# A change to a kernel

A Trainium2 kernel in raw Bass. Each change is traced through the code before it is run; then its result is given, and at the end why.

## The inputs

From the reference program:

~~~python
D_MODEL = 1024
BATCH = 1
SEQ = 256
DEPTH = 1
ATT_HEADS = 8
ATT_KV_HEADS = 2
ATT_HEAD_DIM = 64
ATT_GROUP = ATT_HEADS // ATT_KV_HEADS
WINDOW = 128
ATT_BLOCK = 128
RET_HEADS = 4
RET_KEY_DIM = 128
RET_VAL_DIM = 256
RET_CHUNK = 128
D_FF = -(-8 * D_MODEL // (3 * 256)) * 256
EPS = 1e-6
ATT_Q_W = ATT_HEADS * ATT_HEAD_DIM
ATT_KV_W = ATT_KV_HEADS * ATT_HEAD_DIM
RET_QK_W = RET_HEADS * RET_KEY_DIM
RET_V_W = RET_HEADS * RET_VAL_DIM
IN_WIDTHS = (ATT_Q_W, ATT_KV_W, ATT_KV_W, RET_QK_W, RET_QK_W, RET_V_W, RET_V_W, D_MODEL, D_MODEL)
D_IN = sum(IN_WIDTHS)
CHUNK = 64
MIX_A_WIDTH = D_MODEL // 2
MIX_B_WIDTH = D_MODEL - MIX_A_WIDTH
A_GROUPS = 8
A_GROUP_DIM = MIX_A_WIDTH // A_GROUPS
A_BLOCK = 128
B_HEADS = 8
B_HEAD_DIM = MIX_B_WIDTH // B_HEADS
B_LEFT_CHUNKS = 8
B_BAND = (B_LEFT_CHUNKS + 1) * CHUNK
REL_CLIP = 128
PEER_HEADS = 8
PEER_NKEYS = 128
PEER_EXPERTS = PEER_NKEYS * PEER_NKEYS
PEER_QDIM = 256
PEER_HALF = PEER_QDIM // 2
PEER_TOPK = 16
def setup_inputs(seed=0):
    out = dict(first_inputs(seed))
    for name, value in second_inputs(seed + 1).items():
        if name != "x":
            out[name + "_2"] = value
    return out
def setup_inputs(seed=0):
    import zlib
    import numpy as np
    out = dict(_drawn_inputs(seed))
    spreads = {}
    factors = {'norm_mix': 3.041,
     'att_sinks': 9.862,
     'ret_gn_gain': 6.869,
     'norm_ffn': 3.694,
     'ln_mix_g_2': 3.991,
     'gmlp_norm_g_2': 20.04,
     'q_norm_g_2': 8.0,
     'k_norm_g_2': 8.0,
     'rel_bias_2': 22.477,
     'ln_ffn_g_2': 64.0,
     'gmlp_b_s_2': 3.485}
    for name, (base, spread) in spreads.items():
        noise = np.random.default_rng([zlib.crc32(name.encode()), seed]).standard_normal(out[name].shape)
        drawn = base * np.exp(spread * noise) if base else spread * noise
        out[name] = __import__('jax').numpy.asarray(drawn.astype(out[name].dtype))
    for name, factor in factors.items():
        out[name] = (out[name] * factor).astype(out[name].dtype)
    return out
~~~

## The kernel

This version passes the check below. Parts that the changes do not touch are left out, as marked.

~~~python
import math
from contextlib import ExitStack
# ... lines 3 to 9 stand in the diff
    f32, f32r, u32 = mybir.dt.float32, mybir.dt.float32r, mybir.dt.uint32
    ALU, ACT, AX = mybir.AluOpType, mybir.ActivationFunctionType, mybir.AxisListType
    ds = bass.ds
    P = 128
    S, D = x.shape[1], x.shape[2]
    TB = S // P
    KD = D // P
    EPS = 1e-6
    MASKED = -1e30
# ... lines 19 to 21 left out
    FF = w_gate.shape[2]
    IN2 = w_in_2.shape[2]
    HALF = D // 2
# ... lines 25 to 27 left out
    CHUNK = 512
    AQ, AK, AV, RQ, RKO, RVO = 0, 512, 640, 768, 1280, 1792
    RG, GA, GR = 2816, 3840, 4864
    IN1 = w_in.shape[2]
# ... lines 32 to 39 left out
        at, first = 0, {}
# ... lines 41 to 51 left out
                     ("norm4_00", 1), ("norm4_10", 1), ("mixed_11", 1), ("norm4_01", 1), ("norm4_11", 1))
    MM = numbered(("s_att", 6), ("ret_s", 4), ("o_att", 2), ("ret_state", 2), ("ret_o", 4),
                  ("s_band", 6), ("o_band_0", 1), ("gate", 2), ("o_band_1", 1), ("first_s", 1), ("second_s", 1), ("s_0_1", 1),
                  ("s_1", 2), ("s_2", 2), ("s_3", 2))
    RS = numbered(("norm1", 1), ("ret", 1), ("norm2", 2), ("final", 2), ("band", 1), ("gate", 1), ("norm4", 2))
    NORM = numbered(("norm2", 1), ("norm3", 1), ("norm4", 1))
    HEAD_Q = CHUNK // 2
    M_SECOND = C_OUT2 + 1
    FILLED_FIRST, FILLED_SECOND = C_OUT2 + 3, C_OUT2 + 4
# ... lines 61 to 72 stand in the diff
            return ctx.enter_context(nc.sbuf_tensor(name, shape, dt))
        def sem(name):
            return ctx.enter_context(nc.semaphore(name))
        RAW, BIG, ARENA = 4 * 2048, TB * IN1 + 512, 12288
        AT_RAW = 0
        AT_BIG = AT_RAW + RAW
        AT_ARENA = AT_BIG + BIG
        AT_SPARE = AT_ARENA + ARENA
        SLAB = AT_SPARE + 2 * D
        slab_at = nc.sbuf_base + (-nc.sbuf_base) % 32
        ctx.enter_context(nc.sbuf_tensor("slab", [P, SLAB], f32))
# ... lines 84 to 90 stand in the diff
        uv_at = [AT_BIG + 2 * D * i for i in range(4)] + [AT_ARENA + 8192, AT_SPARE, AT_BIG + 10240, AT_ARENA + 2048]
        uv_ring = [at(f"uv_ring{i}", uv_at[i], [P, 2 * D]) for i in range(RING)]
        proj = at("proj", AT_BIG, [P, TB, IN1])
        proj2 = at("proj2", AT_BIG, [P, TB, IN2])
        ffn_row = at("ffn_row", AT_BIG + 2048, [P, D])
        mix2_row = at("mix2_row", AT_BIG + 3072, [P, D])
        rel_toep = at("rel_toep", AT_BIG + TB * IN2, [P, HEADS, 256])
        final_row = at("final_row", AT_BIG + 7168, [P, D])
        peer_row = at("peer_row", AT_BIG + 10240, [P, D])
# ... lines 100 to 103 left out
        qT = at("qT", AT_ARENA + 6144, [HD, HEADS, S])
        kT = at("kT", AT_ARENA + 8192, [HD, KV_HEADS, S])
        ret_qk = at("ret_qk", AT_ARENA + 8704, [P, RH, 2, S])
        attT = [at("attT_hi", AT_ARENA + 10752, [P, 4, S], f32r), at("attT_lo", AT_ARENA, [P, 4, S], f32r)]
        ret_s = xn[:, 0, :].rearrange("p (h c i) -> p h c i", h=RH, c=TB)
        state = xn[:, 1, :].rearrange("p (h v) -> p h v", h=RH)
        ffT = [at("ffT_hi", AT_ARENA, [P, 22, S], f32r), at("ffT_lo", AT_ARENA + 22 * S, [P, 22, S], f32r)]
        ff_rows = xn[:, 0, :].rearrange("p (a b n) -> p a b n", a=2, b=TB)
        ff_silu = xn[:, 1, :].rearrange("p (a b n) -> p a b n", a=2, b=TB)
        kT2 = at("kT2", AT_ARENA + 8192, [HD, HEADS, S])
        sq = at("sq", AT_ARENA + 10240, [P, D])
        qp = at("qp", AT_ARENA, [P, TB, CHUNK])
        qpT = at("qpT", AT_ARENA + 1024, [P, 4, S])
        out2_split = [[at(f"out2_{name}{q}", place, [P, 1024], f32r) for q, place in enumerate(places)] for name, places in (
            ("hi", (AT_BIG + 5120, AT_BIG + 6144, AT_BIG + 7168, AT_SPARE)),
            ("lo", (AT_ARENA + 8192, AT_ARENA + 9216, AT_SPARE + 1024, AT_ARENA)))]
        first_split = [[at(f"first_{name}{q}", place, [P, 2, HEAD_Q], f32r) for q, place in enumerate(places)] for name, places in (
            ("hi", [AT_ARENA + 6144 + 512 * q for q in range(4)]),
            ("lo", (AT_ARENA + 3072, AT_ARENA + 3584, AT_BIG + 11264, AT_BIG + 11776)))]
# ... lines 123 to 129 stand in the diff
        age = sb("age", [P, P])
        q_pos = sb("q_pos", [P, P])
        k_age = sb("k_age", [P, 1])
        decay_t = at("decay_t", AT_SPARE, [P, RH, P])
        decay_q = at("decay_q", AT_SPARE + 512, [P, RH, P])
        decay_k = sb("decay_k", [P, RH])
        sinks = sb("sinks", [P, HEADS])
        iota16 = sb("iota16", [P, TOPK])
        ws_t = at("ws_t", AT_SPARE + 1024, [P, 8, P])
# ... lines 139 to 151 left out
        T = AT_BIG + 8192
        tk_work = at("tk_work", T, [P, 2 * P])
        tk_rest = at("tk_rest", T + 256, [P, 2 * P])
        cand = at("cand", T + 512, [P, TOPK * TOPK])
        cand_rest = at("cand_rest", T + 768, [P, TOPK * TOPK])
        hit = at("hit", T + 1024, [P, TOPK, TOPK])
        expert = at("expert", T + 1280, [P, TB * PEER_HEADS, TOPK], u32)
        diag = [at(f"diag{i}", T + 1536 + 128 * i, [P, P]) for i in range(4)]
# ... lines 160 to 168 left out
        neg_best = [sb(f"neg_best{i}", [P, 1]) for i in range(2)]
        g_exp = [sb(f"g_exp{i}", [P, TOPK]) for i in range(2)]
        g_sum = [sb(f"g_sum{i}", [P, 1]) for i in range(2)]
        g_inv = sb("g_inv", [P, 1])
        g_soft = [sb(f"g_soft{i}", [P, TOPK]) for i in range(2)]
        hid = [sb(f"hid{i}", [P, TOPK]) for i in range(2)]
        hid_g = [sb(f"hid_g{i}", [P, TOPK]) for i in range(2)]
        wgt = [sb(f"wgt{i}", [P, TOPK]) for i in range(2)]
        gemm = [ctx.enter_context(nc.psum_tensor(f"gemm{i}", [P, CHUNK], f32)) for i in range(4)]
# ... lines 178 to 186 stand in the diff
        out2_hi_ready, out2_lo_ready = sem("out2_hi_ready"), sem("out2_lo_ready")
        first_hi_ready, first_lo_ready = sem("first_hi_ready"), sem("first_lo_ready")
        w_used = sem("w_used")
        g_filled = [sem("g_filled0"), sem("g_filled1")]
        g_free = [sem(f"g_free{i}") for i in range(4)]
        tr_hi = sem("tr_hi")
        tr_filled = sem("tr_filled")
        tr_out = [sem("tr_out0"), sem("tr_out1")]
        mm_filled = sem("mm_filled")
        mm_out = [sem("mm_out0"), sem("mm_out1")]
        consts_made, decay_made, decay_masked = sem("consts_made"), sem("decay_made"), sem("decay_masked")
        var_ready, sd_ready = sem("var_ready"), sem("sd_ready")
        normed = sem("normed")
        squared = sem("squared")
        final_ready = sem("final_ready")
        max_ready, exp_done, probs_ready = sem("max_ready"), sem("exp_done"), sem("probs_ready")
        sink_ready = sem("sink_ready")
        ret_kd_ready, ret_qd_ready, ret_ready = sem("ret_kd_ready"), sem("ret_qd_ready"), sem("ret_ready")
        merged_ready, ff_silu_ready = sem("merged_ready"), sem("ff_silu_ready")
        gate_v_ready, gated_ready, qk_normed = sem("gate_v_ready"), sem("gated_ready"), sem("qk_normed")
        rel_filled, rel_stored, rel_loaded = sem("rel_filled"), sem("rel_stored"), sem("rel_loaded")
        expert_ready, best_ready, gexp_done = sem("expert_ready"), sem("best_ready"), sem("gexp_done")
        row_free, row_dotted = sem("row_free"), sem("row_dotted")
        row_landed = [sem(f"row_landed{i}") for i in range(RING)]
        keys_landed = sem("keys_landed")
        v_landed = [sem("v_landed0"), sem("v_landed1")]
        half_added = sem("half_added")
        soft_ready, gelu_done, wgt_done, diag_ready = sem("soft_ready"), sem("gelu_done"), sem("wgt_done"), sem("diag_ready")
        out_ready, stored = sem("out_ready"), sem("stored")
        dve_held = sem("dve_held")
        dve_step, pool_step = sem("dve_step"), sem("pool_step")
# ... lines 218 to 237 left out
        def query_raw(n, q, cols):
            return raw[:, (C_QUERY + n) % 2, q // 2, (q % 2) * 1024:(q % 2 + 1) * 1024].rearrange("p (k n) -> p k n", k=2)[:, :, cols]
# ... lines 240 to 242 left out
            return w_split[i][:, q, :].rearrange("p (k n) -> p k n", k=2)
        FIRST_COLS = slice(0, HEAD_Q)
        QUERY_COLS = [slice(HEAD_Q, CHUNK)] + 3 * [slice(0, CHUNK)]
        def job_of(name, n):
            return (n % 2, n // 2) if name in NORM else (n // 2, n % 2)
        SQUARES = numbered(("norm1", 4), ("norm2", 4), ("final", 8), ("gate", 2), ("norm4", 4))
        ALL_SQUARES = SQUARES["norm4"] + 4
        IN2_COLS = [D, D + CHUNK, HALF, 2 * D, 0]
        @block.sync
# ... lines 252 to 267 stand in the diff
            def load(c, par, w, at, k_tiles=KD, width=CHUNK, halves=range(2)):
                kh = k_tiles // 2
                for half in halves:
                    half_free(c, half)
                    sp.dma_start(raw[:, par, half, 0:kh * width].rearrange("p (k n) -> p k n", k=kh),
                                 w.rearrange("(k p) n -> p k n", p=P)[:, half * kh:(half + 1) * kh, ds(at, width)]).then_inc(w_landed[par][half], 16)
            def load_ff(c, par, at):
                for half in range(2):
                    half_free(c, half)
                    dst = raw[:, par, half, :].rearrange("p (k n) -> p k n", k=KD // 2)
                    for off, w in ((0, w_gate[0]), (256, w_up[0])):
                        sp.dma_start(dst[:, :, off:off + 256], w.rearrange("(k p) n -> p k n", p=P)[:, half * 4:half * 4 + 4, ds(at, 256)]
                                     ).then_inc(w_landed[par][half], 16)
            def load_down(c, par, kk):
                for half in range(2):
                    half_free(c, half)
# ... lines 284 to 292 stand in the diff
            for n in range(2):
                load(C_ATT + n, n, w_att_o[0], n * CHUNK, k_tiles=4)
            for n in range(2):
                load(C_RET + n, n, w_ret_o[0], n * CHUNK)
            for n in range(2):
                load(C_OUT + n, n, w_out[0], n * CHUNK)
            with sp.Fori(0, 5) as i:
                for j in range(2):
                    load_ff(i * 2 + (C_FF + j), j, i * 512 + 256 * j)
            load_ff(C_FF + 10, 0, 10 * 256)
            load_down(C_DOWN, 1, 0)
            with sp.Fori(0, 5) as i:
                for j in range(2):
                    load_down(i * 2 + (C_DOWN + 1 + j), j, i * 4 + (2 + 2 * j))
            for n in range(5):
                load(C_IN2 + n, n % 2, w_in_2[0], IN2_COLS[n])
            for n in range(2):
                load(C_OUT2 + n, (C_OUT2 + n) % 2, w_out_2[0], n * CHUNK)
            load(C_QUERY, 1, peer_w_query_2[0], 0)
            def load_query(n, half):
                sp.dma_start(raw[:, (C_QUERY + n) % 2, half, :].rearrange("p (k n) -> p k n", k=KD // 2),
                             peer_w_query_2[0].rearrange("(k p) n -> p k n", p=P)[:, half * 4:half * 4 + 4, n * CHUNK:(n + 1) * CHUNK]
                             ).then_inc(w_landed[(C_QUERY + n) % 2][half], 16)
            for half in range(2):
                sp.wait_ge(out2_lo_ready, 2 * half + 2)
                load_query(1, half)
            for half in range(2):
                sp.wait_ge(first_lo_ready, 2 * half + 2)
                sp.wait_ge(lo_ready, 4 * M_SECOND + 2 * half + 2)
                load_query(2, half)
            for half in range(2):
                sp.wait_ge(lo_ready, 4 * (M_SECOND + 1) + 2 * half + 2)
                load_query(3, half)
            sp.wait_ge(out_ready, 1)
            sp.dma_start(out[0, 0:P, :], xn[:, 0, :]).then_inc(stored, 16)
            for n in range(2):
                sp.wait_ge(out_ready, n + 2)
                sp.dma_start(out[0, P:2 * P, n * CHUNK:(n + 1) * CHUNK], xn[:, 1, n * CHUNK:(n + 1) * CHUNK]).then_inc(stored, 16)
            sp.wait_ge(stored, 16 * 3)
        @block.gpsimd
        def _(pool):
            me = Steps(pool, pool_step)
            me.link(nc.gpsimd.memset(ident[:], 0.0))
            nc.gpsimd.affine_select(out=ident[:], in_=ident[:], compare_op=ALU.not_equal, fill=1.0, base=0,
                                    pattern=[[-1, P]], channel_multiplier=1).then_inc(ident_made, 1)
            nc.gpsimd.iota(age[:], pattern=[[1, P]], base=0, channel_multiplier=-1, allow_small_or_imprecise_dtypes=True).then_inc(consts_made, 1)
            nc.gpsimd.iota(q_pos[:], pattern=[[1, P]], base=1, channel_multiplier=0, allow_small_or_imprecise_dtypes=True).then_inc(consts_made, 1)
            nc.gpsimd.iota(k_age[:], pattern=[[0, 1]], base=P - 1, channel_multiplier=-1, allow_small_or_imprecise_dtypes=True).then_inc(consts_made, 1)
            nc.gpsimd.iota(iota16[:], pattern=[[1, TOPK]], base=0, channel_multiplier=0, allow_small_or_imprecise_dtypes=True).then_inc(consts_made, 1)
            me.put(nc.gpsimd.iota(neg_dist[:], pattern=[[1, 2 * P]], base=-P, channel_multiplier=-1, allow_small_or_imprecise_dtypes=True))
            me.settle()
            me.link(nc.gpsimd.affine_select(out=neg_dist[:], in_=neg_dist[:], compare_op=ALU.is_ge, fill=MASKED, base=P,
# ... lines 345 to 350 stand in the diff
            nc.gpsimd.affine_select(out=decay_t[:], in_=decay_t[:], compare_op=ALU.is_ge, fill=0.0, base=0,
                                    pattern=[[0, RH], [1, P]], channel_multiplier=-1).then_inc(decay_masked, 1)
            pool.wait_ge(rel_filled, 1)
            pool.dma_start(rel_dram[:], rel_ext[:]).then_inc(rel_stored, 16)
            pool.wait_ge(rel_stored, 16)
            pool.wait_ge(tr_filled, TR["merged"] + 4)
            pool.dma_start(ws_t[:], gmlp_ws_t).then_inc(aux_landed, 16)
            pool.dma_start(ffn_row[:], norm_ffn[0].partition_broadcast(P)).then_inc(ffn_landed, 16)
            pool.dma_start(rel_toep[:], bass.AP(tensor=rel_dram, offset=P, ap=[[1, P], [512, HEADS], [1, 256]])).then_inc(late_landed, 16)
# ... lines 360 to 371 left out
            for n in range(TB * PEER_HEADS):
                pool.wait_ge(expert_ready, n + 1)
                for k in range(TOPK):
# ... lines 375 to 382 left out
                    nc.gpsimd.indirect_dma_start(
                        out=uv_ring[k % RING][:, 0:(2 * D if whole else D)], out_offset=None, in_=peer_uv,
                        in_offset=bass.IndirectOffsetOnAxis(ap=expert[:, n, k:k + 1], axis=0),
                    ).then_inc(row_landed[k % RING], 16)
            for k in range(APART, TOPK):
                nc.gpsimd.indirect_dma_start(
                    out=uv_ring[k % RING][:, D:2 * D], out_offset=None, in_=peer_uv,
                    element_offset=D, in_offset=bass.IndirectOffsetOnAxis(ap=expert[:, LAST, k:k + 1], axis=0),
                ).then_inc(v_landed[k - APART], 16)
        @block.scalar
        def _(act):
            nc.scalar.preload_act_table(ACT.Sqrt)
            def hi(prev, par, landed_at, n=1024, quarters=range(4)):
                for q in quarters:
                    if q % 2 == (prev is None and q < 2):
                        act.wait_ge(w_landed[par][q // 2], landed_at)
# ... lines 399 to 403 left out
                    if prev is None and q == 0:
                        act.wait_ge(w_first, 16)
                    nc.scalar.activation(w_split[0][:, q, 0:n], raw[:, par, q // 2, (q % 2) * n:(q % 2 + 1) * n], ACT.Copy).then_inc(hi_ready, 1)
            def hi_at(c, **kw):
                hi(c - 1, c % 2, landed(c), **kw)
            def squares(b, half, spill=None):
                cols = slice(half * CHUNK, (half + 1) * CHUNK)
                nc.scalar.activation(junk[:, 4 + 2 * b + half if spill is None else spill, :], x_sb[:, b, cols], ACT.Square, scale=D ** -0.5,
# ... lines 412 to 421 left out
            def root(name, width):
                act.wait_ge(var_ready, RS[name] + 1)
                nc.scalar.activation(sd[:, 0:width], var[:, 0:width], ACT.Sqrt).then_inc(sd_ready, 1)
            def tile_out(c, par, b, dst, func=ACT.Copy, scale=1.0, width=CHUNK):
                act.wait_ge(g_filled[b], c + 1)
                nc.scalar.activation(dst, gemm[2 * par + b][:, 0:width], func, scale=scale).then_inc(g_free[2 * par + b], 1)
            def chunk_out(c, par, dst, func=ACT.Copy, scale=1.0, width=CHUNK):
                for b in range(TB):
                    tile_out(c, par, b, dst(b), func, scale(b), width)
# ... lines 431 to 435 left out
            def tr_out_copy(n, dst, rows=P, scale=1.0, tiles=4):
                act.wait_ge(tr_filled, n + 1)
                nc.scalar.activation(dst, trb[n % 2][0:rows, :].rearrange("p (k t) -> p k t", k=tiles), ACT.Copy, scale=scale).then_inc(tr_out[n % 2], 1)
# ... lines 439 to 441 left out
            def hi_columns(name, jobs=range(4), dst=hT[0], gain=None):
                for n in jobs:
# ... lines 444 to 446 left out
                    if gain is None:
                        nc.scalar.activation(dst[:, 4 * half:4 * half + 4, b * P:(b + 1) * P],
                                             trb[t % 2][:].rearrange("p (k t) -> p k t", k=4), ACT.Copy).then_inc(tr_hi, 1)
                    else:
                        for k in range(4):
                            ins = nc.scalar.activation(dst[:, 4 * half + k, b * P:(b + 1) * P], trb[t % 2][:, k * P:(k + 1) * P], ACT.Copy,
                                                       scale=gains[:, gain + 4 * half + k:gain + 4 * half + k + 1])
                        ins.then_inc(tr_hi, 1)
            def one_hi_columns(name, half, b):
                t = TR[name]
                act.wait_ge(tr_filled, t + 1)
                nc.scalar.activation(hT[0][:, 4 * half:4 * half + 4, b * P:(b + 1) * P], trb[t % 2][:].rearrange("p (k t) -> p k t", k=4),
                                     ACT.Copy).then_inc(tr_hi, 1)
            def norm_behind(name, c):
                residual_in(c, 0)
                hi_at(c + 1, quarters=(0, 1))
                hi_columns(name, (0, 1))
                hi_at(c + 1, quarters=(2, 3))
                squares(0, 1)
                residual_in(c, 1)
                hi_columns(name, (2, 3))
# ... lines 468 to 486 stand in the diff
            for h in range(RH):
                nc.scalar.activation(decay_q[:, h, :], q_pos[:], ACT.Exp, scale=log_decay[h])
                nc.scalar.activation(decay_k[:, h:h + 1], k_age[:], ACT.Exp, scale=log_decay[h])
                nc.scalar.activation(decay_t[:, h, :], age[:], ACT.Exp, scale=log_decay[h]).then_inc(decay_made, 1)
            hi_at(2)
            chunk_out(1, 1, lambda b: proj[:, b, AK:AK + 256], scale=scale_of(SC_MIX), width=256)
            hi_at(3)
            chunk_out(2, 0, lambda b: proj[:, b, RQ:RQ + CHUNK], scale=scale_of(SC_MIX))
# ... lines 495 to 519 left out
            for b in range(TB):
                t = TR["att"] + b
                act.wait_ge(tr_filled, t + 1)
                nc.scalar.activation(attT[0][:, :, b * P:(b + 1) * P], trb[t % 2][:].rearrange("p (k t) -> p k t", k=4), ACT.Copy).then_inc(tr_hi, 1)
# ... lines 524 to 530 left out
            hi_columns("ret", gain=G_RET)
# ... lines 532 to 549 left out
            def ff_hi(f, par):
                p = (TR["ff"] + par) % 2
                act.wait_ge(tr_filled, f + (TR["ff"] + 1))
                nc.scalar.activation(ffT[0][:, ds(f * 2, 2), :].rearrange("p k t -> p (k t)"), trb[p][:], ACT.Copy).then_inc(tr_hi, 1)
# ... lines 554 to 576 left out
            def squares_of(b, half, at, ready, count):
                act.wait_ge(ready, count)
                nc.scalar.activation(junk[:, at + 2 * b + half, :], x_sb[:, b, half * CHUNK:(half + 1) * CHUNK], ACT.Square,
                                     scale=D ** -0.5, accum_out=ss[:, at + 2 * b + half:at + 2 * b + half + 1]).then_inc(squared, 1)
# ... lines 581 to 599 left out
            def key_columns(b):
                for n in (4 * b + 2, 4 * b + 3):
                    tr_out_copy(TR["qk_band"] + n, kT2[:, 4 * (n % 2):4 * (n % 2) + 4, b * P:(b + 1) * P], rows=HD, scale=gains[0:HD, G_K:G_K + 1])
# ... lines 603 to 610 left out
            for b in range(TB):
                act.wait_ge(g_free[b], (C_IN2 + 2) // 2 + 1)
                nc.scalar.activation(xn[:, b, 0:HALF], proj2[:, b, HALF:D], ACT.Square, accum_out=ss[:, b:b + 1]).then_inc(squared, 1)
# ... lines 614 to 626 left out
            def out2_hi(quarters):
                for q in quarters:
                    act.wait_ge(w_landed[0][q // 2], landed(C_OUT2 + 1))
                    nc.scalar.activation(out2_split[0][q][:], raw[:, 0, q // 2, (q % 2) * 1024:(q % 2 + 1) * 1024], ACT.Copy).then_inc(out2_hi_ready, 1)
            def first_hi(quarters):
                for q in quarters:
                    act.wait_ge(w_landed[1][q // 2], landed(C_QUERY))
                    nc.scalar.activation(first_split[0][q][:], query_raw(0, q, FIRST_COLS), ACT.Copy).then_inc(first_hi_ready, 1)
            def query_hi(n, quarters):
                for q in quarters:
                    act.wait_ge(w_landed[(C_QUERY + n) % 2][q // 2], landed(C_QUERY + n))
# ... lines 638 to 673 left out
            def first_query():
# ... lines 675 to 679 left out
                for i, turned in enumerate((age, q_pos)):
                    ins = nc.scalar.activation(turned[:], trb[t % 2][:, i * P:(i + 1) * P], ACT.Copy)
# ... lines 682 to 688 left out
            def second_columns():
                t = TR["second_q"]
                act.wait_ge(tr_filled, t + 1)
                nc.scalar.activation(qpT[:, 2:4, 0:P], trb[t % 2][:, 0:2 * P].rearrange("p (k t) -> p k t", k=2), ACT.Copy).then_inc(tr_out[t % 2], 1)
# ... lines 693 to 727 left out
            def weigh(n, par, b, exp_next=True, after={}):
                act.wait_ge(soft_ready, n + 1)
                for k in range(TOPK):
# ... lines 731 to 739 left out
                    nc.scalar.activation(diag[k % 4][:], ident[:], ACT.Copy, scale=wgt[par][:, k:k + 1]).then_inc(diag_ready, 1)
# ... lines 741 to 766 left out
        def _(dve):
# ... lines 768 to 774 left out
            def lo_at(c, **kw):
                lo(c - 1, c % 2, **kw)
            def lo_columns(name, jobs=range(4), gain=None):
                for n in jobs:
# ... lines 779 to 781 left out
                    if gain is None:
                        V.tensor_tensor(hT[1][:, 4 * half:4 * half + 4, b * P:(b + 1) * P], trb[t % 2][:].rearrange("p (k t) -> p k t", k=4),
                                        hT[0][:, 4 * half:4 * half + 4, b * P:(b + 1) * P].bitcast(f32), ALU.subtract).then_inc(tr_out[t % 2], 1)
                    else:
                        for k in range(4):
                            g = gain + 4 * half + k
                            ins = V.scalar_tensor_tensor(out=hT[1][:, 4 * half + k, b * P:(b + 1) * P], in0=trb[t % 2][:, k * P:(k + 1) * P],
                                                         scalar=gains[:, g:g + 1], in1=hT[0][:, 4 * half + k, b * P:(b + 1) * P].bitcast(f32),
                                                         op0=ALU.mult, op1=ALU.subtract)
                        ins.then_inc(tr_out[t % 2], 1)
            def one_lo_columns(name, half, b):
                t = TR[name]
                dve.wait_ge(tr_hi, SPLIT[name] + 1)
                cols = slice(b * P, (b + 1) * P)
                V.tensor_tensor(hT[1][:, 4 * half:4 * half + 4, cols], trb[t % 2][:].rearrange("p (k t) -> p k t", k=4),
                                hT[0][:, 4 * half:4 * half + 4, cols].bitcast(f32), ALU.subtract).then_inc(tr_out[t % 2], 1)
# ... lines 798 to 800 left out
            def inverse_root(at, width, job, dst=None, done=None):
                dve.wait_ge(sd_ready, job + 1)
                r, t, v = rstd[:, at:at + width], newton[:, at:at + width], var[:, at:at + width]
                me.link(V.reciprocal(r, sd[:, at:at + width]))
                if width == 1:
# ... lines 806 to 818 left out
            def variance(name, b):
                dve.wait_ge(squared, SQUARES[name] + (4 if b else 2 if name == "norm4" else 3))
                V.tensor_scalar(var[:, b:b + 1], ss[:, 2 * b:2 * b + 1], ss[:, 2 * b + 1:2 * b + 2], EPS, ALU.add, ALU.add).then_inc(var_ready, 1)
            def gained(b, half, row):
                cols = slice(half * CHUNK, (half + 1) * CHUNK)
                V.tensor_tensor(xn[:, b, cols], x_sb[:, b, cols], row[:, cols], ALU.mult).then_inc(normed, 1)
            for q in range(4):
                for k in (2 * q, 2 * q + 1):
                    dve.wait_ge(xt_hi, k + 1)
# ... lines 828 to 838 stand in the diff
                    t = TR["q_att"] + n
                    copy_out_tr(t, qT[:, 4 * four:4 * four + 4, b * P:(b + 1) * P], trb[t % 2][0:HD, :].rearrange("p (h t) -> p h t", h=4))
            query_heads((0, 1))
            dve.wait_ge(rel_loaded, 16)
            me.put(V.tensor_copy(rel_ext[:, 0:127], rel_ext[:, 127:128].to_broadcast([HEADS, 127])))
            V.tensor_copy(rel_ext[:, 127 + REL:512], rel_ext[:, 126 + REL:127 + REL].to_broadcast([HEADS, 512 - 127 - REL])).then_inc(rel_filled, 1)
            lo_at(2)
            query_heads((2, 3))
            lo_at(3, quarters=(0,))
            t = TR["k_att"]
            copy_out_tr(t, kT[:].rearrange("p h t -> p (h t)"), trb[t % 2][0:HD, :])
# ... lines 850 to 856 left out
            dve.wait_ge(sinks_landed, 16)
# ... lines 858 to 869 left out
            def row_max(b, jobs_out):
                for p in range(2):
                    dve.wait_ge(mm_out[p], (MM["s_att"] + jobs_out) // 2)
                me.link(V.tensor_reduce(mx[:, b, :], probs_of[b], axis=AX.X, op=ALU.max))
# ... lines 874 to 896 left out
            for h in range(RH):
# ... lines 898 to 901 left out
                copy_out_tr(t, ret_qk[:, h, :, :].rearrange("p a t -> p (a t)"), trb[t % 2][:])
# ... lines 903 to 928 left out
            for b in range(TB):
                t = TR["att"] + b
                dve.wait_ge(tr_hi, SPLIT["att"] + b + 1)
                V.tensor_tensor(attT[1][:, :, b * P:(b + 1) * P], trb[t % 2][:].rearrange("p (k t) -> p k t", k=4),
# ... lines 933 to 956 left out
            lo_columns("ret", gain=G_RET)
# ... lines 958 to 1015 left out
            def ff_lo(f, par):
                p = (TR["ff"] + par) % 2
                dve.wait_ge(tr_hi, f + (SPLIT["ff"] + 1))
                V.tensor_tensor(ffT[1][:, ds(f * 2, 2), :].rearrange("p k t -> p (k t)"), trb[p][:],
# ... lines 1020 to 1041 left out
            dve.wait_ge(aux_landed, 16)
# ... lines 1043 to 1051 left out
            def times_gain(b):
                for n in range(2):
                    cols = slice(n * CHUNK, (n + 1) * CHUNK)
                    V.tensor_tensor(x_sb[:, b, cols], x_sb[:, b, cols], final_row[:, cols], ALU.mult).then_inc(final_ready, 1)
# ... lines 1056 to 1082 left out
            for b in range(TB):
                qk = proj2[:, b, D:2 * D]
                me.link(V.tensor_tensor(sq[:], qk, qk, ALU.mult))
                me.link(V.tensor_reduce(ss[:, 16 * b:16 * b + 16], sq[:].rearrange("p (h d) -> p h d", d=HD), axis=AX.X, op=ALU.add))
            V.tensor_scalar(var[:, 0:32], ss[:, 0:32], 1.0 / HD, EPS, ALU.mult, ALU.add).then_inc(var_ready, 1)
            inverse_root(0, 32, RS["band"])
            for b in range(TB):
                qk = proj2[:, b, D:2 * D].rearrange("p (h d) -> p h d", d=HD)
                V.tensor_tensor(qk, qk, rstd[:, 16 * b:16 * b + 16].unsqueeze(2).to_broadcast([P, 16, HD]), ALU.mult).then_inc(qk_normed, 1)
            def query_band(b):
                for n in (4 * b, 4 * b + 1):
                    t, four = TR["qk_band"] + n, n % 2
                    dve.wait_ge(tr_filled, t + 1)
                    V.tensor_scalar(qT[:, 4 * four:4 * four + 4, b * P:(b + 1) * P], trb[t % 2][0:HD, :].rearrange("p (h t) -> p h t", h=4),
                                    gains[0:HD, G_Q:G_Q + 1], HD_SCALE, ALU.mult, ALU.mult).then_inc(tr_out[t % 2], 1)
# ... lines 1098 to 1104 left out
            def band_max(b, jobs_out):
# ... lines 1106 to 1109 left out
                me.link(V.tensor_reduce(mx[:, b, :], probs_of[b], axis=AX.X, op=ALU.max))
# ... lines 1111 to 1124 left out
            for b in range(TB):
                V.scalar_tensor_tensor(out=proj2[:, b, HALF:D], in0=proj2[:, b, HALF:D], scalar=rstd[:, b:b + 1], in1=gate_row[:],
# ... lines 1127 to 1131 left out
            def band_out(b):
# ... lines 1133 to 1136 left out
                V.tensor_tensor(proj2[:, b, D:D + HALF].rearrange("p (h d) -> p h d", h=HEADS), mmb[m % 2][:].rearrange("p (h d) -> p h d", h=HEADS),
                                den[:, b, :].unsqueeze(2).to_broadcast([P, HEADS, HD]), ALU.mult).then_inc(mm_out[m % 2], 1)
            def gate_out(n):
                m = MM["gate"] + n
                dve.wait_ge(mm_filled, MM["gate"] + 2)
                for b in range(TB):
                    ins = V.tensor_tensor(proj2[:, b, HALF + 4 * n * HD:HALF + 4 * (n + 1) * HD].rearrange("p (g c) -> p g c", g=4),
                                          mmb[m % 2][:].rearrange("p (g b c) -> p g b c", g=4, b=TB)[:, :, b, :],
                                          gains[:, G_BS + 4 * n:G_BS + 4 * n + 4].unsqueeze(2).to_broadcast([P, 4, HD]), ALU.add)
# ... lines 1146 to 1149 left out
            def gated(b):
# ... lines 1151 to 1153 left out
                V.tensor_tensor(proj2[:, b, 0:HALF], proj2[:, b, 0:HALF], proj2[:, b, HALF:D], ALU.mult).then_inc(gated_ready, 1)
# ... lines 1155 to 1215 left out
            def select(n, par, scores=(), part=range(4), loaded=False):
# ... lines 1217 to 1232 left out
                if 3 in part:
# ... lines 1234 to 1236 left out
                    for a in range(2):
# ... lines 1238 to 1240 left out
                        me.link(V.tensor_reduce(picked[:, a, :], hit[:], axis=AX.X, op=ALU.add))
                    me.link(V.scalar_tensor_tensor(out=eidx_f[:], in0=picked[:, 0, :], scalar=float(NKEYS), in1=picked[:, 1, :], op0=ALU.mult, op1=ALU.add))
                    V.tensor_copy(expert[:, ds(n, 1), :].rearrange("p a k -> p (a k)"), eidx_f[:]).then_inc(expert_ready, 1)
            def dots(n, par, b, rows):
                for k in rows:
                    dve.wait_ge(row_landed[k % RING], n * 32 + 16 * (k // RING + 1))
                    u_row = uv_ring[k % RING][:, 0:D]
                    V.tensor_tensor_reduce(out=u_row, in0=u_row, in1=xn[:, b, :], scale=1.0, scalar=0.0, op0=ALU.mult,
# ... lines 1249 to 1261 left out
            def first_tile_out():
                dve.wait_ge(row_free, RING + ROWS)
                for n in range(2):
                    cols = slice(n * CHUNK, (n + 1) * CHUNK)
                    ins = V.tensor_tensor(xn[:, 0, cols], gemm[n][:], x_sb[:, 0, cols], ALU.add)
# ... lines 1267 to 1269 left out
            def last_tile_out():
                for n in range(2):
# ... lines 1272 to 1275 left out
                    cols = slice(n * CHUNK, (n + 1) * CHUNK)
                    V.tensor_tensor(xn[:, 1, cols], gemm[2 + n][:], x_sb[:, 1, cols], ALU.add).then_inc(out_ready, 1)
# ... lines 1278 to 1305 left out
        def _(pe):
            def tr_bank(n):
                if n >= 2:
                    pe.wait_ge(tr_out[n % 2], n // 2)
                return trb[n % 2]
# ... lines 1311 to 1318 left out
            def turn(n, sources, rows=P):
                bank = tr_bank(n)
                for i, src in enumerate(sources):
                    last = nc.tensor.transpose(bank[0:rows, i * P:i * P + src.shape[0]], src, ident[0:src.shape[0], 0:src.shape[0]])
                last.then_inc(tr_filled, 1)
            def three(bank, act_k, w, b, first, last):
                cols = slice(b * P, (b + 1) * P)
                nc.tensor.matmul(bank, act_k[0][:, cols], w[0], start=first, stop=False)
                nc.tensor.matmul(bank, act_k[0][:, cols], w[1], start=False, stop=False)
                return nc.tensor.matmul(bank, act_k[1][:, cols], w[0], start=False, stop=last)
# ... lines 1329 to 1333 left out
            def product(c, par, free_at, lhs=hT, k_tiles=KD, width=CHUNK, before={}, ready=None, by_tile=False):
                per = k_tiles // 4
                for q, b in [(q, b) for b in range(TB) for q in range(4)] if by_tile else [(q, b) for q in range(4) for b in range(TB)]:
# ... lines 1337 to 1344 left out
                    for j in range(per):
                        k = q * per + j
                        last = three(gemm[2 * par + b][:, 0:width], [a[:, k, :] for a in lhs],
                                     [w[:, q, j * width:(j + 1) * width] for w in w_split], b, k == 0, k == k_tiles - 1)
# ... lines 1349 to 1356 left out
            def columns_ready(name):
                def wait(q, b):
                    if q % 2 == 0:
                        tr_ready(TR[name] + [n for n in range(4) if job_of(name, n) == (q // 2, b)][0])
                return wait
            def norm_columns(name, b):
                def rows(n, half, b):
                    pe.wait_ge(normed, 4 * NORM[name] + n + 1)
                    return xn[:, b, half * CHUNK:(half + 1) * CHUNK]
# ... lines 1366 to 1373 stand in the diff
                for n in jobs:
                    b, four = n // 2, n % 2
                    turn(TR["q_att"] + n, [proj[:, b, AQ + (4 * four + i) * HD:AQ + (4 * four + i + 1) * HD] for i in range(4)], rows=HD)
            def turn_key_heads():
                for b in range(TB):
                    pe.wait_ge(g_free[2 + b], 1)
                turn(TR["k_att"], [proj[:, b, AK + g * HD:AK + (g + 1) * HD] for g in range(KV_HEADS) for b in range(TB)], rows=HD)
            def scores(name, keys, jobs=range(6)):
# ... lines 1382 to 1400 left out
            product_at(1, width=256, before={(2, 0): lambda: turn_query_heads((0, 1))})
# ... lines 1402 to 1480 left out
            def ff_rows_turned(i, par):
# ... lines 1482 to 1485 left out
                for fk in range(2):
                    for b in range(TB):
                        at = fk * S + b * P
                        last = nc.tensor.transpose(trb[p][:, at:at + P], ff_rows[:, par, b, fk * P:(fk + 1) * P], ident[:])
# ... lines 1490 to 1515 left out
            def turn_band(b, is_k):
                if not is_k:
                    pe.wait_ge(qk_normed, b + 1)
                for four in range(2):
                    at = D + HALF * is_k + 4 * four * HD
# ... lines 1521 to 1532 left out
            def band_values(b, heads=range(HEADS)):
# ... lines 1534 to 1539 left out
                for h in heads:
                    for kb in range(b + 1):
                        last = nc.tensor.matmul(bank[:, h * HD:(h + 1) * HD], probs_t[:, (h if b == 0 else 8 + 2 * h + kb), :],
                                                proj2[:, kb, 2 * D + h * HD:2 * D + (h + 1) * HD], start=(kb == 0), stop=(kb == b))
# ... lines 1544 to 1554 left out
            def mixed_columns(half, b):
# ... lines 1556 to 1559 left out
                turn(TR[f"mixed_{half}{b}"], [proj2[:, b, D * half + i * P:D * half + (i + 1) * P] for i in range(4)])
            def norm4_columns(half, b):
                pe.wait_ge(normed, 4 * NORM["norm4"] + 2 * b + half + 1)
                turn(TR[f"norm4_{half}{b}"], [xn[:, b, half * CHUNK + i * P:half * CHUNK + (i + 1) * P] for i in range(4)])
# ... lines 1564 to 1659 left out
            def add_rows(b, i, begin=False, end=False, after={}):
                for k in range(TOPK):
# ... lines 1662 to 1665 left out
                    for n in range(2):
                        last = nc.tensor.matmul(gemm[2 * b + n][:], diag[k % 4][:], uv_ring[k % RING][:, D + n * CHUNK:D + (n + 1) * CHUNK],
# ... lines 1668 to 1685 left out
            add_rows(0, 2, after={0: part(2, 1, 0), 2: part(2, 2, 0), 4: part(2, 3, 0), 6: turned(2, 0), 8: scored(2, 0), 10: part(2, 0, 1), 13: part(2, 1, 1)})
            add_rows(0, 3, after={0: part(2, 2, 1), 3: part(2, 3, 1), 6: turned(2, 1), 8: scored(2, 1), 12: part(3, 0, 0), 14: part(3, 1, 0)})
            add_rows(0, 4, after={0: part(3, 2, 0), 2: part(3, 3, 0), 5: turned(3, 0), 7: scored(3, 0), 9: part(3, 0, 1), 12: part(3, 1, 1)})
            add_rows(0, 5, after={0: part(3, 2, 1), 3: part(3, 3, 1), 6: turned(3, 1), 8: scored(3, 1)})
            add_rows(0, 6)
            add_rows(0, PEER_HEADS - 1, end=True)
            for b in range(TB):
                pe.wait_ge(g_free[2 + b], FREED_SECOND[b] + 3)
            add_rows(1, 0, begin=True)
# ... lines 1695 to 1701 stand in the diff
    import numpy as np
    import concourse.bacc as bacc
    from concourse.bass_utils import run_bass_kernel_spmd
# ... lines 1705 to 1715 stand in the diff
        a = np.ascontiguousarray(laid[name])
        arrays[f"in_{name}"] = a
        args.append(nc.dram_tensor(f"in_{name}", a.shape, mybir.dt.from_np(a.dtype), kind="ExternalInput").ap())
    out = nc.dram_tensor("out", inputs["x"].shape, mybir.dt.float32, kind="ExternalOutput").ap()
    two_block_kernel(nc, *args, out)
    result = run_bass_kernel_spmd(nc, [arrays], core_ids=[0])
    return result.results[0]["out"]
~~~

## The check

Each version is built for the chip and then run in the instruction-level simulator with its race detector on. The run must end, and the outputs must be finite and agree with the reference within bounds. A version can fail by a data race, a semaphore race, a deadlock, NaN or inf, wrong values, a read of memory that it has not written, or a refusal by the build. The simulator fills memory that was never written with NaN and refuses most reads of bytes that still belong to an earlier tile. The race detector takes semaphore waits and drains, with what follows from them, as order. Queue order serves between TensorE's matmuls and transposes, except in the row-tile case below; on another engine it does not order a compute instruction's write after an earlier compute instruction's read, whatever the distance. It also counts as data races, when nothing orders them, two engines on one PSUM bank and 32-partition quadrant, reads included; two matmuls from different row tiles of one tiling mode into one bank and quadrant; and two Pool instructions in which different Q7 cores both read or both write the same 16 partitions, the cores being counted from each operand's start partition. A wait on an engine's compute instruction covers its earlier compute instructions. Most reads of SBUF or PSUM bytes last written under another tensor's name are refused, padding included.

## Change 1, to the kernel above

~~~diff
--- before.py
+++ after.py
@@ -3,7 +3,7 @@
 import concourse.bass as bass
 from concourse import mybir
 def two_block_kernel(
-    nc, x, x_t, gain_cols, w_in, att_sinks, w_att_o, w_ret_o, w_out, norm_ffn, w_gate, w_up, w_down,
+    nc, x, x_t, w_in, att_sinks, w_att_o, w_ret_o, w_out, norm_ffn, w_gate, w_up, w_down,
     final_norm, ln_mix_g_2, w_in_2, gmlp_norm_g_2, gmlp_ws_t, rel_bias_2,
     w_out_2, ln_ffn_g_2, peer_w_query_2, peer_keys_t, peer_uv, out,
 ):
@@ -61,12 +61,13 @@
     FREED_OUT2 = [(C_OUT2 + 1) // 2 + 1, C_OUT2 // 2 + 1]
     FREED_SECOND = [FREED_OUT2[1] + 2, FREED_OUT2[1] + 1]
     SCORE_JOBS = [(0, 0, 4), (0, 4, 4), (1, 0, 2), (1, 2, 2), (1, 4, 2), (1, 6, 2)]
-    G_RET, G_BS, G_Q, G_K, G_MIX, G_COLS = 0, 8, 16, 17, 18, 26
+    G_RET, G_BS, G_Q, G_K, G_MIX, G_COLS = 0, 8, 16, 17, 18, 32
     SC_MIX, SC_AQ, SC_FFN, SC_FINAL, SC_IN2, SC_PEER, SC_COLS = 0, 2, 4, 6, 8, 10, 12
     SCALES = numbered(("norm1", 1), ("norm2", 2), ("final", 1), ("norm4", 2))
     RING = 8
     ROWS = PEER_HEADS * TOPK
     APART = TOPK - 2
+    WARM = 24
     ctx = ExitStack()
     with ctx:
         def sb(name, shape, dt=f32):
@@ -84,7 +85,9 @@
         def at(name, offset, shape, dt=f32):
             return nc.alloc_sbuf_tensor_at(name, shape, dt, offset=slab_at + 4 * offset)
         x_sb = sb("x_sb", [P, TB, D])
-        xn = sb("xn", [P, TB, D])
+        gains_xT = sb("gains_xT", [P, G_COLS + TB * D])
+        gains = gains_xT[:, 0:G_COLS]
+        xn = gains_xT[:, G_COLS:G_COLS + TB * D].rearrange("p (b d) -> p b d", b=TB)
         hT = [sb("hT_hi", [P, KD, S], f32r), sb("hT_lo", [P, KD, S], f32r)]
         w_split = [sb("w_hi", [P, 4, 1024], f32r), sb("w_lo", [P, 4, 1024], f32r)]
         raw = at("raw", AT_RAW, [P, 2, 2, 2048])
@@ -123,7 +126,6 @@
         keys_t = at("keys_t", AT_ARENA + 10240, [P, HP, P])
         peer_sc = at("peer_sc", AT_ARENA + 4096, [P, TB * PEER_HEADS, 2 * P])
         ident = sb("ident", [P, P])
-        gains = sb("gains", [P, G_COLS])
         scales = sb("scales", [P, SC_COLS])
         xT = xn[:].rearrange("p a b -> p (a b)").rearrange("p (k t) -> p k t", k=KD)
         neg_dist = sb("neg_dist", [P, 2 * P])
@@ -178,9 +180,9 @@
         trb = [ctx.enter_context(nc.psum_tensor(f"trb{i}", [P, CHUNK], f32)) for i in range(2)]
         mmb = [ctx.enter_context(nc.psum_tensor(f"mmb{i}", [P, CHUNK], f32)) for i in range(2)]
         x_landed, ident_made = [sem("x_landed0"), sem("x_landed1")], sem("ident_made")
-        gains_landed, aux_landed, sinks_landed = sem("gains_landed"), sem("aux_landed"), sem("sinks_landed")
+        aux_landed, sinks_landed = sem("aux_landed"), sem("sinks_landed")
         ffn_landed, late_landed = sem("ffn_landed"), sem("late_landed")
-        xt_landed, w_first = [sem("xt_landed0"), sem("xt_landed1")], sem("w_first")
+        xt_landed, w_first = [sem(f"xt_landed{i}") for i in range(3)], sem("w_first")
         xt_hi, xt_split, scale_ready, ws_masked = sem("xt_hi"), sem("xt_split"), sem("scale_ready"), sem("ws_masked")
         w_landed = [[sem(f"w_landed{p}{h}") for h in range(2)] for p in range(2)]
         hi_ready, lo_ready = sem("hi_ready"), sem("lo_ready")
@@ -252,16 +254,17 @@
         def _(sp):
             def load_x(b):
                 sp.dma_start(x_sb[:, b, :], x[0, b * P:(b + 1) * P, :]).then_inc(x_landed[b], 16)
-            sp.dma_start(gains[:], gain_cols).then_inc(gains_landed, 16)
             def load_xt(piece, k, n):
-                sp.dma_start(xT[:, k:k + n, :], x_t[:, k:k + n, :]).then_inc(xt_landed[piece], 16)
+                cols = slice(G_COLS + k * S if k else 0, G_COLS + (k + n) * S)
+                sp.dma_start(gains_xT[:, cols], x_t[:, cols]).then_inc(xt_landed[piece], 16)
             def load_first(k, landed):
                 sp.dma_start(raw[:, 0, 0, k * CHUNK:(k + 2) * CHUNK].rearrange("p (k n) -> p k n", k=2),
                              w_in[0].rearrange("(k p) n -> p k n", p=P)[:, k:k + 2, 0:CHUNK]).then_inc(landed, 16)
             load_xt(0, 0, 2)
             load_first(0, w_first)
-            load_xt(1, 2, 6)
+            load_xt(1, 2, 2)
             load_first(2, w_landed[0][0])
+            load_xt(2, 4, 4)
             def half_free(c, half):
                 if not (isinstance(c, int) and c < 2):
                     sp.wait_ge(lo_ready, (c - 2) * 4 + (2 * half + 2))
@@ -284,9 +287,9 @@
                     sp.dma_start(raw[:, par, half, 0:D].unsqueeze(1),
                                  w_down[0].rearrange("(k p) n -> p k n", p=P)[:, ds(kk + half, 1), :]).then_inc(w_landed[par][half], 16)
             load(0, 0, w_in[0], 0, halves=(1,))
+            load(1, 1, w_in[0], AK, width=256)
             for b in range(TB):
                 load_x(b)
-            load(1, 1, w_in[0], AK, width=256)
             with sp.Fori(0, 5) as i:
                 for j in range(2):
                     load(i * 2 + (2 + j), j, w_in[0], i * (2 * CHUNK) + (RQ + j * CHUNK))
@@ -345,6 +348,7 @@
                                             pattern=[[-1, 2 * P]], channel_multiplier=1))
             nc.gpsimd.affine_select(out=neg_dist[:], in_=neg_dist[:], compare_op=ALU.is_gt, fill=MASKED, base=0,
                                     pattern=[[1, 2 * P]], channel_multiplier=-1).then_inc(consts_made, 1)
+            pool.wait_ge(w_landed[0][1], 16)
             pool.dma_start(rel_ext[:, 127:127 + REL], rel_bias_2[0]).then_inc(rel_loaded, 16)
             pool.dma_start(sinks[:], att_sinks[0].partition_broadcast(P)).then_inc(sinks_landed, 16)
             pool.wait_ge(decay_made, RH)
@@ -468,19 +472,18 @@
                 root_of(name, 0)
                 squares(1, 1)
                 root_of(name, 1)
-            act.wait_ge(gains_landed, 16)
             for q in range(4):
-                if q < 2:
+                if q < 3:
                     act.wait_ge(xt_landed[q], 16)
                 for k in (2 * q, 2 * q + 1):
                     nc.scalar.activation(hT[0][:, k, :], xT[:, k, :], ACT.Copy, scale=gains[:, G_MIX + k:G_MIX + k + 1]).then_inc(xt_hi, 1)
                 hi(None, 0, landed(0), quarters=(q,))
+            hi_at(1, n=512)
             for b in range(TB):
                 act.wait_ge(x_landed[b], 16)
                 for half in range(2):
                     squares(b, half)
             root("norm1", TB)
-            hi_at(1, n=512)
             scaled("norm1", 1)
             chunk_out(0, 0, lambda b: proj[:, b, AQ:AQ + CHUNK], scale=scale_of(SC_AQ))
             act.wait_ge(consts_made, 5)
@@ -828,11 +831,11 @@
                     V.scalar_tensor_tensor(out=hT[1][:, k, :], in0=xT[:, k, :], scalar=gains[:, G_MIX + k:G_MIX + k + 1],
                                            in1=hT[0][:, k, :].bitcast(f32), op0=ALU.mult, op1=ALU.subtract).then_inc(xt_split, 1)
                 lo(None, 0, quarters=(q,))
+            lo_at(1, n=512)
             dve.wait_ge(squared, SQUARES["norm1"] + 4)
             both_variances(0).then_inc(var_ready, 1)
             inverse_root(0, TB, RS["norm1"], dst=scales[:, SC_MIX:SC_MIX + TB])
             V.tensor_scalar(scales[:, SC_AQ:SC_AQ + TB], scales[:, SC_MIX:SC_MIX + TB], HD_SCALE, None, ALU.mult).then_inc(scale_ready, 1)
-            lo_at(1, n=512)
             def query_heads(jobs):
                 for n in jobs:
                     b, four = n // 2, n % 2
@@ -1366,8 +1369,10 @@
                 return lambda: columns(name, rows, (2 * b, 2 * b + 1))
             def first_columns(q, b):
                 pe.wait_ge(xt_split, 2 * q + 2)
+            pe.wait_ge(ident_made, 1)
+            for n in range(WARM):
+                nc.tensor.matmul(trb[0][:, 0:P], ident[:], ident[:], start=True, stop=True)
             product_at(0, ready=first_columns)
-            pe.wait_ge(ident_made, 1)
             def turn_query_heads(jobs):
                 for b in range(TB):
                     pe.wait_ge(g_free[b], 1)
@@ -1695,7 +1700,7 @@
             with pe.Fori(0, PEER_HEADS - 2) as i:
                 add_rows(1, i + 1)
             add_rows(1, PEER_HEADS - 1, end=True)
-NAMES = ["x", "x_t", "gain_cols", "w_in", "att_sinks", "w_att_o", "w_ret_o", "w_out", "norm_ffn", "w_gate", "w_up", "w_down",
+NAMES = ["x", "x_t", "w_in", "att_sinks", "w_att_o", "w_ret_o", "w_out", "norm_ffn", "w_gate", "w_up", "w_down",
          "final_norm", "ln_mix_g_2", "w_in_2", "gmlp_norm_g_2", "gmlp_ws_t", "rel_bias_2",
          "w_out_2", "ln_ffn_g_2", "peer_w_query_2", "peer_keys_t", "peer_uv"]
 def kernel(**inputs):
@@ -1705,11 +1710,12 @@
     laid = dict(inputs)
     laid["peer_keys_t"] = np.asarray(inputs["peer_sub_keys_2"])[0].reshape(16, 128, 128).transpose(2, 0, 1)
     laid["peer_uv"] = np.concatenate([np.asarray(inputs["peer_u_2"])[0], np.asarray(inputs["peer_v_2"])[0]], axis=1)
-    laid["x_t"] = np.asarray(inputs["x"])[0].reshape(256, 8, 128).transpose(2, 1, 0)
     laid["gmlp_ws_t"] = np.asarray(inputs["gmlp_w_s_2"])[0].transpose(2, 0, 1)
     head_gains = [np.pad(np.asarray(inputs[name]), ((0, 0), (0, 64))) for name in ("q_norm_g_2", "k_norm_g_2")]
-    laid["gain_cols"] = np.concatenate([np.asarray(inputs["ret_gn_gain"]).reshape(8, 128), np.asarray(inputs["gmlp_b_s_2"])[0], *head_gains,
-                                        np.asarray(inputs["norm_mix"]).reshape(8, 128)], axis=0).T
+    gain_cols = np.concatenate([np.asarray(inputs["ret_gn_gain"]).reshape(8, 128), np.asarray(inputs["gmlp_b_s_2"])[0], *head_gains,
+                                np.asarray(inputs["norm_mix"]).reshape(8, 128)], axis=0).T
+    x_t = np.asarray(inputs["x"])[0].reshape(256, 8, 128).transpose(2, 1, 0).reshape(128, 2048)
+    laid["x_t"] = np.concatenate([np.pad(gain_cols, ((0, 0), (0, 6))), x_t], axis=1)
     nc = bacc.Bacc("TRN2", target_bir_lowering=False, num_devices=1)
     arrays, args = {}, []
     for name in NAMES:
~~~

### Trace

1. The hunks, in order.
- Signature and `NAMES`: `gain_cols` leaves both.
- `G_COLS` goes from 26 to 32; `WARM = 24` is new.
- `gains` and `xn` become views of one tensor `gains_xT` [128, 2080]; the separate `gains` allocation goes.
- `gains_landed` goes; `xt_landed` grows to three semaphores.
- SP: `load_xt` writes column slices of `gains_xT` in pieces (0,0,2), (1,2,2), (2,4,4); the gains DMA goes; `load(1, ...)` moves ahead of `load_x`.
- Pool: `wait_ge(w_landed[0][1], 16)` stands before the `rel_ext` and `sinks` DMAs.
- ACT: the `gains_landed` wait goes; `q < 3` waits on `xt_landed[q]`; `hi_at(1, n=512)` moves ahead of the squares.
- DVE: `lo_at(1, n=512)` moves ahead of the norm1 variance.
- PE: the `ident_made` wait moves up; 24 matmuls into `trb[0][:, 0:P]` precede `product_at(0)`.
- Host: `x_t` becomes [128, 6 + 26 + 2048].

2. Layout and views. `gain_cols` has 8 + 8 + 1 + 1 + 8 = 26 columns, padded by 6 to 32, matching `G_COLS`. The host `x_t` holds element (p, k, t) at column 32 + 256k + t. `xT` regroups `xn` as `(a b)` then `(k t)` with k = 8, so `xT[:, k, :]` is columns 32 + 256k onward of `gains_xT`, the same place. The `(a b)` merge is contiguous, b stepping 1024 over d of 1024. `xn` starts at byte 128 of the row, aligned for fp32. Removing `gain_cols` from both `NAMES` and the signature keeps the positional arguments paired. The tensors' own sizes grow by 6 × 4 = 24 bytes per partition.

3. The `load_xt` slices. Piece 0: k = 0, so columns 0:544, the gains plus k = 0, 1. Piece 1: 544:1056, k = 2, 3. Piece 2: 1056:2080, k = 4 to 7. The three cover all 2080 columns once, pad included, and each has its own semaphore with one increment of 16.

4. Does ACT read `xT` or `gains` early? q = 0 waits `xt_landed[0]` and reads k = 0, 1 and `gains` columns 18, 19, all in piece 0. q = 1 waits piece 1 for k = 2, 3. q = 2 waits piece 2 for k = 4, 5. q = 3 reads k = 6, 7 with no wait, but the q = 2 wait already stands earlier on the same queue. The removed `gains_landed` wait is replaced by the piece 0 wait. DVE reads `xT[:, k, :]` and `gains` after `wait_ge(xt_hi, k + 1)`, which follows from those ACT waits. Later readers (`G_RET`, `G_Q`, `G_K`, `G_BS`) come on ACT and DVE after these waits. Later writes to `xn` (`gained`, `first_tile_out`) touch columns 32 and up, under the name `gains_xT`, and leave the gains alone.

5. SP order. `load(1, 1, ...)` has c = 1, so `half_free` emits no wait; it writes `raw[:, 1, ...]`, untouched before, and increments `w_landed[1][half]` to 16. `load_first(2, w_landed[0][0])` and `load(0, ..., halves=(1,))` keep their semaphores. Moving `load_x` behind it alters only issue order; `x_landed[b]` is still awaited by ACT before the squares.

6. The new Pool wait: can different increments meet it? `w_landed[0][1]` reaches 16 from `load(0, halves=(1,))`. The next increment is `load(2, 0, ...)`, half 1, behind `sp.wait_ge(lo_ready, 4)`. `lo_ready` 4 is DVE's chunk 0 quarter 3; that subtraction follows ACT's `hi`, which with `prev is None` waits at q = 1 on `w_landed[0][0]` and at q = 2 (2 % 2 == False) on `w_landed[0][1]` at `landed(0)`. The body of `lo` is left out. So the second DMA issues only after the first has fully landed, and 16 can only come from the first. Pool may arrive when the value is already 32; a `wait_ge` is still met, and the Pool guards no data with it.

7. Does the Pool wait close a cycle? `load(0, halves=(1,))` depends on no wait on SP. All `consts_made` increments precede the Pool wait, as does `ident_made`. DVE's waits on `rel_loaded` and `sinks_landed` are merely met later. No cycle passes through this line.

8. ACT's moved `hi_at(1, n=512)`. It waits `w_landed[1][q // 2]` at q = 0 and 2, then overwrites `w_split[0][:, q, 0:512]`, read by PE's product 0 and by DVE's `lo`. The waits for `prev = 0` (lines 399 to 403) are left out; they travel with the call. Can they wait on something now behind it? Product 0 needs `xt_split` and chunk 0's hi and lo, all issued before. It needs no squares, `root` or scales: the scales enter at `chunk_out(0, ...)`, after the product. The `hi_ready` order is unchanged, chunk 0 giving 1 to 4 and chunk 1 giving 5 to 8.

9. DVE's moved `lo_at(1, n=512)` against ACT. Now ACT runs hi(1), squares, `root`; DVE runs lo(1), waits `squared`, variance, `inverse_root`. lo(1) needs hi(1), which precedes the squares; the squares need only `x_landed`; `root` needs `var_ready` from DVE after lo(1). The chain is acyclic. `lo_ready` still counts 5 to 8 for chunk 1. `hi_at(1)` used to follow `root`; what followed from that was ordering on `var` and `sd`, which `hi` does not touch. The squares write `junk` and `ss`, disjoint from `w_split`, with the `junk` allocation left out.

10. The warm-up matmuls. `pe.wait_ge(ident_made, 1)` orders them after the Pool `affine_select`, so `ident` holds finite values. Both operands are fp32 SBUF [128, 128], the output fp32 PSUM of 128 columns, inside one bank; `add_rows` uses fp32 operands in `matmul` the same way with `diag` and `uv_ring`. All 24 write the same bytes with `start=True, stop=True`, full 128-row tiles, and the Trainium skill's TensorE page states that matmuls start and end in program order.

11. Bank `trb[0]` against other engines. No other engine touches `trb[0]` before a `tr_filled` or `tr_hi` wait. The first `tr_filled` increment sits on a transpose issued after the warm-up on PE, and a wait on that instruction covers the earlier ones. The first transposes into the bank, with `tr_bank(n)` for n < 2 waiting nothing, overwrite `bank[0:rows, ...]` and readers take `[0:HD, :]` only. Leftover identity in partitions 64 to 127 is overwritten before any 128-row read, since `turn` writes all rows it hands out. Each group is closed by `stop=True`. Product 0 writes `gemm`, other banks, and gains only an earlier dependence on `ident_made`.

12. Weighing. No fault follows from the printed lines. The riskiest new access is the gains read on ACT without `gains_landed`, closed by `act.wait_ge(xt_landed[q], 16)` at q = 0 over columns 0:544. Next is the Pool wait on the reused `w_landed[0][1]`, closed by `half_free`'s `lo_ready` wait. The moved `hi_at(1)` rests partly on left-out waits that move with it. The version is expected to pass.

Verdict before the run: it passes the check (chance of passing: 85 in 100).

### Result

The version passed the check. It also gave the right result on a Trainium2 chip.

## Why change 1 passed

A near version read memory that it had not written, or went out of bounds:

~~~text
RuntimeError: Attempt to read data for sbuf tensor xn_49 (id: 8) accessed memory that's potentially conflicting with
  - gains_xT_51 (line 87, 
~~~

From that version to this one:

~~~diff
--- before.py
+++ after.py
@@ -80,6 +80,5 @@
         AT_ARENA = AT_BIG + BIG
         AT_SPARE = AT_ARENA + ARENA
-        AT_GAINS = AT_SPARE + 2 * D
-        SLAB = AT_GAINS + G_COLS + TB * D
+        SLAB = AT_SPARE + 2 * D
         slab_at = nc.sbuf_base + (-nc.sbuf_base) % 32
         ctx.enter_context(nc.sbuf_tensor("slab", [P, SLAB], f32))
@@ -87,7 +86,7 @@
             return nc.alloc_sbuf_tensor_at(name, shape, dt, offset=slab_at + 4 * offset)
         x_sb = sb("x_sb", [P, TB, D])
-        xn = at("xn", AT_GAINS + G_COLS, [P, TB, D])
-        gains = at("gains", AT_GAINS, [P, G_COLS])
-        gains_xT = at("gains_xT", AT_GAINS, [P, G_COLS + TB * D])
+        gains_xT = sb("gains_xT", [P, G_COLS + TB * D])
+        gains = gains_xT[:, 0:G_COLS]
+        xn = gains_xT[:, G_COLS:G_COLS + TB * D].rearrange("p (b d) -> p b d", b=TB)
         hT = [sb("hT_hi", [P, KD, S], f32r), sb("hT_lo", [P, KD, S], f32r)]
         w_split = [sb("w_hi", [P, 4, 1024], f32r), sb("w_lo", [P, 4, 1024], f32r)]
~~~

The change folds the gains and the transposed input into one DMA stream: `sp.dma_start(gains_xT[:, cols], x_t[:, cols])`, over columns 0:544, 544:1056 and 1056:2080. The readers use `xT` (a regrouping of `xn`) and `gains`. The check refuses most reads of bytes last written under another tensor's name. That rule comes from the check's statement and the message.

This version meets it because `gains = gains_xT[:, 0:G_COLS]` and `xn = gains_xT[:, G_COLS:G_COLS + TB * D].rearrange(...)` are slices of one tensor, so writer and readers share the name `gains_xT`.

The near version placed `xn` and `gains` as separate tensors over the bytes of `gains_xT`, with `at("xn", AT_GAINS + G_COLS, ...)`, `at("gains", ...)` and `at("gains_xT", ...)`. The DMA wrote as `gains_xT`, and the message names a read of `xn_49` in conflict with `gains_xT_51`. The reader is likely ScalarE's first activation on `xT[:, k, :]`; the message names no instruction. The addresses agreed there, so a chip would likely have read the right bytes (not run).

Ordering holds through `act.wait_ge(xt_landed[q], 16)` for `q < 3`: piece 0 carries the gains and replaces `gains_landed`, and the wait at q = 2 covers k = 4 to 7.

The trace in hindsight. The forecast was right. Steps 2 to 4 decided it, though the shared name `gains_xT`, listed in step 1, was applied to an access only for later writes, and step 12 left it out of the risks.

Step 9 is false in "what followed from that was ordering on `var` and `sd`": the `var_ready` wait in `root` also covered DVE's four earlier `lo(None, 0, ...)` calls, which step 8 lists as readers of the `w_split[0]` that `hi` overwrites.

Steps 6, 8, 9 and 11 rested on left-out lines (`lo`, the `prev` waits in `hi`, `junk`, `copy_out_tr`); step 10 leaned on `add_rows` for fp32 operands. The pass settles these for the checker, and the chip run gave the right result.

To carry over. When two loads are merged into one DMA over a new combined SBUF tensor, check that each old name is a slice of that tensor and not a second allocation at the same offset, and that every reader is ordered after the piece holding its columns, by its own wait or through another engine's wait and increment, as DVE is here through `xt_hi`.
